# A change to a kernel

A Trainium2 kernel in raw Bass. Each change is traced through the code before it is run; then its result is given, and at the end why.

## The inputs

From the reference program:

~~~python
D_MODEL = 1024
BATCH = 1
SEQ = 2048
DEPTH = 1
CHUNK = 64
Q_BLOCK = 128
D_MIX = D_MODEL
DIFF_HEADS = 4
DIFF_QK_DIM = 64
DIFF_V_DIM = 2 * DIFF_QK_DIM
DIFF_WIDTH = DIFF_HEADS * DIFF_V_DIM
MLA_HEADS = 4
MLA_Q_RANK = 256
MLA_KV_RANK = 128
MLA_NOPE_DIM = 128
MLA_ROPE_DIM = 64
MLA_QK_DIM = MLA_NOPE_DIM + MLA_ROPE_DIM
MLA_V_DIM = 128
MLA_WIDTH = MLA_HEADS * MLA_V_DIM
ROPE_THETA = 10000.0
REL_BUCKETS = 32
REL_MAX_DIST = 128
RMS_EPS = 1e-6
NEG_INF = -1e30
COL_DIFF_Q = DIFF_HEADS * 2 * DIFF_QK_DIM
COL_DIFF_K = DIFF_HEADS * 2 * DIFF_QK_DIM
COL_DIFF_V = DIFF_WIDTH
COL_MLA_CQ = MLA_Q_RANK
COL_MLA_CKV = MLA_KV_RANK
COL_MLA_KR = MLA_ROPE_DIM
COL_GATE = D_MIX
IN_COLS = COL_DIFF_Q + COL_DIFF_K + COL_DIFF_V + COL_MLA_CQ + COL_MLA_CKV + COL_MLA_KR + COL_GATE
D_DN = 512
DN_HEADS = 4
DN_HEAD_DIM = 128
CONV_WIDTH = 4
D_ATT = 512
ATT_HEADS = 8
ATT_HEAD_DIM = 64
DILATED_PATTERNS = ((128, 1), (512, 4), (2048, 16))
N_BUCKETS = 32
MAX_DISTANCE = 2048
def setup_inputs(seed=0):
    out = dict(first_inputs(seed))
    for name, value in second_inputs(seed + 1).items():
        if name != "x":
            out[name + "_2"] = value
    return out
def setup_inputs(seed=0):
    import zlib
    import numpy as np
    out = dict(_drawn_inputs(seed))
    spreads = {}
    factors = {'rel_bias': 4.235,
     'ada_b': 4.332,
     'norm_g': 3.74,
     'diff_q_norm': 8.0,
     'diff_k_norm': 8.0,
     'diff_lambda': 8.0,
     'diff_sub_norm': 3.977,
     'mla_q_a_norm': 8.0,
     'mla_kv_a_norm': 8.0,
     'w_uq': 3.994,
     'w_uk': 4.279,
     'mla_q_norm': 8.0,
     'mla_k_norm': 8.0,
     'q_norm_w_2': 8.0,
     'k_norm_w_2': 8.0,
     'rel_bias_2': 14.494,
     'a_log_2': 3.899,
     'dt_bias_2': 3.282,
     'dn_norm_w_2': 6.566}
    for name, (base, spread) in spreads.items():
        noise = np.random.default_rng([zlib.crc32(name.encode()), seed]).standard_normal(out[name].shape)
        drawn = base * np.exp(spread * noise) if base else spread * noise
        out[name] = __import__('jax').numpy.asarray(drawn.astype(out[name].dtype))
    for name, factor in factors.items():
        out[name] = (out[name] * factor).astype(out[name].dtype)
    return out
~~~

## The kernel

This version passes the check below. Parts that the changes do not touch are left out, as marked.

~~~python
import math
from contextlib import ExitStack
import numpy as np
import concourse.bass as bass
from concourse import mybir
F32 = mybir.dt.float32
I32 = mybir.dt.int32
ALU = mybir.AluOpType
ACT = mybir.ActivationFunctionType
X_AXIS = mybir.AxisListType.X
P = 128
S = 2048
D = 1024
TILES = S // P
KD = D // P
# ... lines 16 to 18 left out
DIFF_HEADS, QK = 4, 64
MLA_HEADS, NOPE, ROPE = 4, 128, 64
MQK = NOPE + ROPE
HALF = ROPE // 2
Q_RANK, KV_RANK = 256, 128
BUCKETS = 32
BIAS_LEN = 3 * P
# ... lines 26 to 31 stand in the diff
    if isinstance(value, int) and value <= 0:
        return
    eng.wait_ge(sem, value)
# ... lines 35 to 42 left out
def is_tile(t, n):
    return isinstance(t, int) and t == n
class Chain:
    def __init__(self, eng, sem):
        self.eng, self.sem, self.base, self.count = eng, sem, 0, 0
# ... lines 48 to 58 left out
    def sb(self, name, shape, dt=F32):
        return self.ctx.enter_context(self.nc.sbuf_tensor(f"{self.name}_{name}", shape, dt))
    def ps(self, name, shape=(P, 512)):
        return self.ctx.enter_context(self.nc.psum_tensor(f"{self.name}_{name}", list(shape), F32))
    def sem(self, name):
        sem = self.ctx.enter_context(self.nc.semaphore(f"{self.name}_{name}", self.FIRST_SEM + len(self.sems)))
        self.sems.append(sem)
        return sem
# ... lines 67 to 222 left out
            link(dve.tensor_tensor(g["shift"][:, :], p_col[:, 0:KD], bcol[:, 0:KD], ALU.add))
            link(dve.tensor_tensor(scol[:, :], p_col[:, KD:2 * KD], bcol[:, KD:2 * KD], ALU.add))
            link(dve.scalar_tensor_tensor(g["gain"][:, :], scol[:, :], 1.0, gcol[:, :], ALU.add, ALU.mult))
            dve.wait_ge(s_gate, 1)
            link(dve.tensor_tensor(g["gate"][:, :], p_gate[:, :], bgate[:, :], ALU.add))
CHUNKS = {"c": (3 * 512, 448), "dq": (0, 512), "dk": (512, 512), "dv": (1024, 512),
# ... lines 229 to 231 left out
RING_NAMES = [n for n, _ in RING_ORDER]
RING = 4
def ring_slot(name, parity):
    return (len(RING_ORDER) * parity + RING_NAMES.index(name)) % RING
# ... lines 236 to 243 left out
def project_one(nc, g, a):
    with ExitStack() as ctx:
        m = Memory(nc, ctx, "p1")
        w_in = m.sb("w_in", [P, KD, IN_1])
        w_uq = m.sb("w_uq", [P, 2, MLA_HEADS * MQK])
        w_ukv = m.sb("w_ukv", [P, 2, 512])
        x_in = m.sb("x_in", [P, 2, D])
        xs = m.sb("xs", [P, 2, D])
        junk, junk_c = m.sb("junk", [P, 2, D]), m.sb("junk_c", [P, 384])
        hT = m.sb("hT", [P, 2, KD, P])
# ... lines 254 to 258 left out
        cT = m.sb("cT", [P, 3, P])
        kr = m.sb("kr", [P, 2, ROPE])
        pj = m.sb("pj", [P, 16, QK])
        sqd = m.sb("sqd", [P, 16, QK])
        pjn = m.sb("pjn", [P, 16, QK])
        qk = m.sb("qk", [P, 8, MQK])
# ... lines 265 to 278 left out
        p_x = [m.ps(f"p_x{i}", [P, 4, P]) for i in range(2)]
        ring = [m.ps(f"ring{i}") for i in range(RING)]
        p_t = [m.ps(f"p_t{i}", [P, 4, P]) for i in range(2)]
        s_w, s_g, s_x = m.sem("w"), m.sem("g"), [m.sem("x0"), m.sem("x1")]
        made = {n: m.sem("made_" + n) for n in RING_NAMES}
        used = {n: m.sem("used_" + n) for n in RING_NAMES}
        s_ssx, s_vx, s_rx, s_xs = (m.sem(x) for x in ("ssx", "vx", "rx", "xs"))
        s_xT, s_hA, s_hV = m.sem("xT"), m.sem("hA"), m.sem("hV")
        s_ssc, s_vc, s_rc = (m.sem(x) for x in ("ssc", "vc", "rc"))
        s_sqd, s_vd, s_rd, s_pjn = (m.sem(x) for x in ("sqd", "vd", "rd", "pjn"))
        s_qa, s_rot, s_sqq, s_vq, s_rq, s_qkn = (m.sem(x) for x in ("qa", "rot", "sqq", "vq", "rq", "qkn"))
        s_tm, s_te = m.sem("tm"), m.sem("te")
        o_d, o_q, o_v, o_vm, o_g = (m.sem(x) for x in ("o_d", "o_q", "o_v", "o_vm", "o_g"))
        s_sp = m.sem("sp")
# ... lines 293 to 381 left out
        def _(act):
            def stats_x(t, u):
                act.wait_ge(s_x[u], (t - u) * 8 + 16)
                wait_from(act, s_vx, t - 1)
                act.activation(junk[:, u, :], x_in[:, u, :], ACT.Square,
                               accum_out=ssx[:, u:u + 1]).then_inc(s_ssx, 1)
            def scale_x(t, u):
# ... lines 389 to 400 stand in the diff
            def body(t, u):
# ... lines 402 to 414 stand in the diff
                    act.wait_ge(made["c"], t + 1)
                    wait_from(act, s_vc, t)
                    c = ring[ring_slot("c", u)]
# ... lines 418 to 421 left out
                    wait_from(act, s_pjn, t)
                    chunk("dq", t, u, pj[:, 0:8, :].rearrange("p h d -> p (h d)"), ACT.Copy)
                    chunk("dk", t, u, pj[:, 8:16, :].rearrange("p h d -> p (h d)"), ACT.Copy)
                if not is_tile(t, 0):
                    wait_from(act, s_qkn, t - 1)
                    for j in range(2):
# ... lines 428 to 430 left out
                        act.activation(pe_raw[:, 2 * j:2 * j + 2, :], src[:, :, NOPE:MQK],
                                       ACT.Copy).then_inc(used[f"q{j}"], 1)
                    act.wait_ge(made["kn"], t)
                    act.activation(qk[:, 4:8, 0:NOPE], ring[ring_slot("kn", u)][:, :].rearrange(
                        "p (h d) -> p h d", h=4), ACT.Copy).then_inc(used["kn"], 1)
                    act.activation(pe_raw[:, 4:8, :], wide(kr[:, 1 - u, :], 1, 4), ACT.Copy).then_inc(s_qa, 1)
                    wait_from(act, o_vm, (t - 1) * 16)
                    act.wait_ge(made["vm"], t)
                    act.activation(st_vm[:, :], ring[ring_slot("vm", u)][:, :], ACT.Copy).then_inc(used["vm"], 1)
# ... lines 440 to 445 stand in the diff
            pairs(act, body)
            body(TILES, 0)
        @block.tensor
        def _(pe):
            def turn_bank(t, j, srcs, ready, value):
                pe.wait_ge(ready, value)
                wait_from(pe, s_te, t * 6 + j - 1)
                for n, src in enumerate(srcs):
                    last = pe.transpose(p_t[j % 2][:, n, :], src, g["ident"][:, :])
                last.then_inc(s_tm, 1)
            def free(name, t):
                other, tile = ring_before(name, t)
                wait_from(pe, used[other], tile + 1)
            def chunk(name, t, u):
                lo, n = CHUNKS[name]
                free(name, t)
                for k in range(KD):
# ... lines 463 to 511 stand in the diff
        def _(dve):
            def variance(dst, src, n, done):
                return dve.tensor_scalar(dst, src, 1.0 / n, EPS, ALU.mult, ALU.add).then_inc(done, 1)
            def evacuate(t, j, parts, stored=None, count=0):
# ... lines 516 to 518 left out
                for dst, src, gain in parts:
                    last = dve.tensor_scalar(dst, src, gain, None, ALU.mult)
                last.then_inc(s_te, 1)
# ... lines 522 to 539 stand in the diff
                    evacuate(t - 1, 1, [(st_d[:, 0], p_t[1][:, :, :], gq_d[:, 0:1])], o_d, 32)
                    evacuate(t - 1, 2, [(st_d[:, 1], p_t[0][:, :, :], gk_ds[:, 0:1])], o_d, 32)
                if not is_tile(t, TILES):
                    c = ring[ring_slot("c", u)]
# ... lines 544 to 558 left out
                if not is_tile(t, 0):
# ... lines 560 to 575 left out
                    dve.wait_ge(s_rq, t)
# ... lines 577 to 582 stand in the diff
                                        (st_p[:, 2:4], p_t[1][:, 2:4, :], gk_p[:, 0:1])], o_q, 64)
# ... lines 584 to 590 left out
def attention(nc, g, a, kind):
    diff = kind == "d"
# ... lines 593 to 604 left out
    with ExitStack() as ctx:
        m = Memory(nc, ctx, "a" + kind)
        qT, kT, v = (m.sb(x, [P, 2, S]) for x in ("qT", "kT", "v"))
# ... lines 608 to 610 left out
        else:
            bias = m.sb("bias", [P, DIFF_HEADS, 2 * P])
# ... lines 613 to 624 left out
        s_ld = [m.sem("ld0"), m.sem("ld1")]
        s_bias, s_mask, s_head, s_st = m.sem("bias"), m.sem("mask"), m.sem("head"), [m.sem("st0"), m.sem("st1")]
# ... lines 627 to 632 stand in the diff
            sp.wait_ge(s_oe, units * (h + 1) + 2)
            col0 = (0 if diff else 512) + P * h
# ... lines 635 to 637 left out
        def _(sp):
# ... lines 639 to 644 left out
            for h in range(4):
# ... lines 646 to 648 left out
                for dst, src in ((qT, "qT"), (kT, "kT")):
                    sp.dma_start(dst[:, u, :], a[src + ("_d" if diff else "_n")][h]).then_inc(s_ld[u], 16)
                sp.dma_start(v[:, u, :].rearrange("p (t d) -> p t d", d=P),
                             a["v_" + ("d" if diff else "m")][:, bass.ts(h, P)].rearrange(
                                 "(t p) d -> p t d", p=P)).then_inc(s_ld[u], 16)
                if not diff:
# ... lines 655 to 666 stand in the diff
                    body(j, u, j * 2 + u)
        @block.gpsimd
        def _(pool):
            if not diff:
# ... lines 671 to 673 left out
            else:
                pool.wait_ge(s_bias, 16 * DIFF_HEADS)
                pool.memset(bias[0:CHUNK, :, P + CHUNK:2 * P], NEG).then_inc(s_mask, 1)
# ... lines 677 to 776 left out
        def _(dve):
# ... lines 778 to 783 left out
            def head(j, u, h):
                adds = [0]
                def maximum(n, c):
                    i = ORDER[n]
                    for k in range(groups(i)):
# ... lines 789 to 792 left out
                        lo = max(0, (i - 1 if diff else i) * P - 512 * k)
                        if lo < keys:
                            first = 512 * k + lo - (i - 1) * P
# ... lines 796 to 845 left out
            ADDS = sum(maps * ((2 if i and i % GROUP == 0 else 1) if diff else 1) for i in ORDER)
            heads(dve, head)
def output(nc, g, a, layer):
# ... lines 849 to 855 stand in the diff
        if not first:
# ... lines 857 to 864 left out
        p_x = [[m.ps(f"p_x{i}{j}", [P, 4, P]) for i in range(2)] for j in range(2)]
        p_y = [m.ps(f"p_y{i}", [P, D]) for i in range(2)]
        s_w, s_sub, s_ld, s_x = m.sem("w"), m.sem("sub"), [m.sem("ld0"), m.sem("ld1")], [m.sem("x0"), m.sem("x1")]
        s_subs, s_sq, s_gs, s_ss, s_var, s_rs, s_nrm, s_mix = (
            m.sem(x) for x in ("subs", "sq", "gs", "ss", "var", "rs", "nrm", "mix"))
# ... lines 870 to 876 stand in the diff
        LOADS = 2 if first else 5
        @block.sync
        def _(sp):
            passed = lambda: sp.sem_inc(s_sub2, 1)
            def load(t, u):
                rows = bass.ds(t * P, P)
                if first:
                    sp.dma_start(raw[:, u, :], src[rows, :]).then_inc(s_ld[u], 16)
                    sp.dma_start(gate[:, u, :], a["g_1"][rows, :]).then_inc(s_ld[u], 16)
                else:
                    sp.dma_start(raw[:, u, 0:512], src[rows, 0:512]).then_inc(s_ld[u], 16)
                    sp.dma_start(gate[:, u, 512:D], a["gas"][rows, :]).then_inc(s_ld[u], 16)
                    for n in range(3):
                        sp.dma_start(ua[:, u, n, :, :].rearrange("p h x -> p (h x)"),
                                     a["u_att"][n, rows, :]).then_inc(s_ld[u], 16)
# ... lines 892 to 896 left out
# ... lines 897 to 907 stand in the diff
                    passed()
                    load(t + 2, u)
                if not isinstance(t, int) or 1 <= t < TILES - 1:
# ... lines 911 to 915 left out
# ... lines 916 to 922 stand in the diff
# ... lines 923 to 967 left out
        def _(pe):
            def turn(t, u):
# ... lines 970 to 972 left out
                for half, evacuated in ((0, s_eA), (1, s_eV)):
                    wait_from(pe, evacuated, t - 1)
                    for n in range(4):
                        last = pe.transpose(p_x[u][half][:, n, :], raw[:, u, bass.ts(4 * half + n, P)],
# ... lines 977 to 983 stand in the diff
# ... lines 984 to 986 left out
                for j in range(2):
                    for k in range(KD):
# ... lines 989 to 1049 left out
NAMES_2 = list(CHUNKS_2)
RING_2 = 3
# ... lines 1052 to 1054 left out
TURNS_2 = 8
# ... lines 1056 to 1065 stand in the diff
        cw = m.sb("cw", [P, TAPS, CH])
# ... lines 1067 to 1076 stand in the diff
        p_x = [m.ps(f"p_x{i}", [P, 4, P]) for i in range(2)]
        ring = [m.ps(f"ring{i}") for i in range(RING_2)]
        p_t = [m.ps(f"p_t{i}", [P, 4, P]) for i in range(2)]
        s_g, s_x = m.sem("g"), [m.sem("x0"), m.sem("x1")]
        made = {n: m.sem("made_" + n) for n in NAMES_2}
        used = {n: m.sem("used_" + n) for n in NAMES_2}
        s_ssx, s_vx, s_rx, s_xs = (m.sem(x) for x in ("ssx", "vx", "rx", "xs"))
        s_xT, s_hA, s_hV = m.sem("xT"), m.sem("hA"), m.sem("hV")
        s_sqd, s_vd, s_rd, s_pjn = (m.sem(x) for x in ("sqd", "vd", "rd", "pjn"))
        s_tm, s_te, s_tap, s_tail, s_silu = (m.sem(x) for x in ("tm", "te", "tap", "tail", "silu"))
        o_a, o_dn, o_v, o_z, o_g = (m.sem(x) for x in ("o_a", "o_dn", "o_v", "o_z", "o_g"))
        s_sp, s_red, s_gs = m.sem("sp"), m.sem("red"), m.sem("gs")
# ... lines 1089 to 1150 left out
        def _(act):
            def stats_x(t, u):
                act.wait_ge(s_x[u], (t - u) * 8 + 16)
                wait_from(act, s_vx, t)
                act.activation(junk[:, :], x_in[:, u, :], ACT.Square,
                               accum_out=ssx[:, u:u + 1]).then_inc(s_ssx, 1)
# ... lines 1157 to 1166 stand in the diff
                act.activation(dst, ring[NAMES_2.index(name) % RING_2][:, 0:n], func).then_inc(used[name], 1)
            def body(t, u):
# ... lines 1169 to 1180 stand in the diff
                    wait_from(act, s_tm, (t - 1) * TURNS_2 + 3)
                    for n in range(3):
                        chunk(f"cv{n}", t, ct[:, bass.ts(n, 512)], ACT.Copy)
                    wait_from(act, s_pjn, t)
                    wait_from(act, s_sqd, t)
                    chunk("aq", t, pj[:, 0:8, :].rearrange("p h d -> p (h d)"), ACT.Copy)
                    chunk("ak", t, pj[:, 8:16, :].rearrange("p h d -> p (h d)"), ACT.Copy)
                if not is_tile(t, 0):
                    act.wait_ge(s_tap, t * TAPS)
                    act.activation(y[:, :, :], y[:, :, :], ACT.Silu).then_inc(s_silu, 1)
# ... lines 1191 to 1196 stand in the diff
                    chunk("ga", t, st_g[:, :], ACT.Silu)
                    chunk("ba", t, g["ba"][:, bass.ds(t, 1), :].rearrange("p o n -> p (o n)"), ACT.Copy)
# ... lines 1199 to 1201 left out
        def _(pe):
            def turn_bank(t, j, srcs, ready, value):
                pe.wait_ge(ready, value)
                wait_from(pe, s_te, t * TURNS_2 + j - 1)
                for n, src in enumerate(srcs):
                    last = pe.transpose(p_t[j % 2][:, n, :], src, g["ident"][:, :])
                last.then_inc(s_tm, 1)
            def chunk(name, t, u):
                lo, n = CHUNKS_2[name]
                at = NAMES_2.index(name)
# ... lines 1212 to 1244 stand in the diff
        def _(dve):
            def evacuate(t, j, dst, gain=None, stored=None, count=0):
# ... lines 1247 to 1250 left out
                if gain is None:
                    dve.tensor_copy(dst, src).then_inc(s_te, 1)
                else:
                    dve.tensor_scalar(dst, src, gain, None, ALU.mult).then_inc(s_te, 1)
            dve.memset(cc[:, :, 0:TAPS - 1], 0.0).then_inc(s_tail, 1)
# ... lines 1256 to 1274 stand in the diff
                        evacuate(t - 1, j, cc[:, 4 * j:4 * j + 4, TAPS - 1:])
                    evacuate(t - 1, 3, st_a[:, 0], gqs[:, 0:1], o_a, 32)
                    evacuate(t - 1, 4, st_a[:, 1], gk[:, 0:1], o_a, 32)
                    dve.wait_ge(s_te, (t - 1) * TURNS_2 + 3)
# ... lines 1279 to 1291 left out
                if not is_tile(t, TILES):
# ... lines 1293 to 1295 left out
                    dve.wait_ge(s_red, t + 1)
# ... lines 1297 to 1302 stand in the diff
                        evacuate(t - 1, j, dst, None, o_dn, 16)
# ... lines 1304 to 1308 left out
def delta(nc, g, a):
    with ExitStack() as ctx:
        m = Memory(nc, ctx, "dn")
        H = DN_HEADS
# ... lines 1313 to 1323 left out
        kn, kb, qn, qd, gcw = (sm(x, H, P) for x in ("kn", "kb", "qn", "qd", "gcw"))
# ... lines 1325 to 1334 left out
        p_tb, p_u, p_t1, p_x, p_xt, p_w, p_o, p_s = (m.ps(x, [P, H, P]) for x in (
# ... lines 1336 to 1342 stand in the diff
        (s_A, s_AT, s_QK, s_a1, s_x0, s_atd, s_qks, s_atm, s_t1, s_t1e, s_xm, s_x, s_u, s_wm, s_uv, s_wT) = (
            m.sem(x) for x in ("A", "AT", "QK", "a1", "x0", "atd", "qks", "atm", "t1", "t1e", "xm", "x", "u",
# ... lines 1345 to 1351 left out
        at = lambda ap, t: ap[:, bass.ds(t, 1), :].rearrange("p o h -> p (o h)")
        heads = lambda ap: ap.rearrange("p (h d) -> p h d", d=P)
# ... lines 1354 to 1356 left out
        def _(sp):
            passed = lambda: sp.sem_inc(s_sp, 1)
            def load(t, u):
                sp.dma_start(qkv[:, u, :], a["dn_tok"][bass.ds(t * P, P), :]).then_inc(s_ld[u], 16)
            load(0, 0)
            load(1, 1)
            sp.dma_start(masks[:, :, :], a["delta_masks"].rearrange("n p x -> p n x")).then_inc(s_c, 16)
# ... lines 1364 to 1369 stand in the diff
                    passed()
# ... lines 1371 to 1373 left out
                if full(t):
# ... lines 1375 to 1377 left out
                    sp.dma_start(zs[:, u, :], a["zs"][bass.ds(t * P, P), :]).then_inc(s_lz[u], 16)
# ... lines 1379 to 1382 left out
                                 y[:, :, :].rearrange("p h d -> p (h d)")).then_inc(o_y, 16)
# ... lines 1384 to 1389 stand in the diff
                pool.wait_ge(s_ld[u], (t - u) * 8 + 16)
                wait_from(pool, s_ss, t)
                qk = heads(qkv[:, u, 0:1024])
                pool.tensor_tensor(sqk[:, :, :], qk, qk, ALU.mult).then_inc(s_sqk, 1)
# ... lines 1394 to 1632 left out
        def _(dve):
            link = Chain(dve, s_ch)
            dve.wait_ge(s_c, 16 * CONSTS)
            link(dve.tensor_tensor(xa[:, :, :], g["ba"][:, :, H:2 * H], wide(dtb[:, :], 1, TILES), ALU.add))
# ... lines 1637 to 1732 left out
            def output(t):
                dve.wait_ge(s_in, t + 1)
                dve.wait_ge(s_oi, t + 1)
                wait_from(dve, s_on, t)
                dve.tensor_tensor(oo[:, :, :], oi[:, :, :], p_w[:, :, :], ALU.add).then_inc(s_o, 1)
# ... lines 1738 to 1790 left out
RUNS = [(0, True, TILES - 1, 1), (0, False, 1, 1), (1, True, 4, 3), (1, False, 4, 1), (2, False, 16, 1)]
# ... lines 1792 to 1798 stand in the diff
        probs = m.sb("probs", [P, HALVES, PER_HALF, 2 * P])
        pT = m.sb("pT", [P, HALVES, PER_HALF, 2 * P])
        stat = m.sb("stat", [P, HALVES, PER_HALF, 2])
        ost = m.sb("ost", [P, HALVES, PER_HALF, ROW])
# ... lines 1803 to 1809 stand in the diff
        s_qs, s_S, s_add, s_ng, s_exp, s_T, s_eA, s_eV, s_st, s_O, s_o, s_out = (two(x) for x in (
            "qs", "S", "add", "ng", "exp", "T", "eA", "eV", "st", "O", "o", "out"))
        s_sp, s_pp, s_gp = m.sem("sp"), m.sem("pp"), m.sem("gp")
# ... lines 1813 to 1828 left out
        def run_all(eng, turn, before=None, each=None):
# ... lines 1830 to 1848 left out
        HEAD_OF_SLOT = [0, 2, 1, 3]
# ... lines 1850 to 1857 stand in the diff
                r = DILATIONS[pattern]
                for n in range(TILES // r) if r > 1 else [0]:
                    src = a["av"].rearrange("(n p) d -> p n d", p=P) if r == 1 else \
                        a["av"][n * P * r:(n + 1) * P * r, :].rearrange("(p r) d -> p r d", r=r)
# ... lines 1862 to 1942 left out
        def _(act):
            def turn(run, own, last, nxt, seq):
                K = P * keys(run)
                for hh in range(HALVES):
# ... lines 1947 to 1950 left out
                    if own is not None:
# ... lines 1952 to 1954 left out
                        for h in range(PER_HALF):
                            last_e = act.activation(probs[:, hh, h, 0:K], p_s[hh][:, h, 0:K], ACT.Exp,
                                                    bias=stat[:, hh, HEAD_OF_SLOT[h], 1:2],
# ... lines 1958 to 1988 left out
# ... lines 1989 to 1995 stand in the diff
                r, back = DILATIONS[RUNS[run][0]], int(RUNS[run][1])
                n, rho = place(run, *own)
                for hh in range(HALVES):
# ... lines 1999 to 2001 left out
                    pool.tensor_copy(ks[:, hh, :, 0:P * keys(run)],
                                     tokens(kT[:, 2 * hh:2 * hh + 2, :], r, n, rho, back)).then_inc(s_qs[hh], 1)
            run_all(pool, turn)
def constants():
# ... lines 2006 to 2018 left out
    at = np.arange(BIAS_LEN)
# ... lines 2020 to 2058 left out
def program(nc, a):
    for name, shape in SCRATCH.items():
        a[name] = nc.dram_tensor(name, shape, F32).ap()
    with ExitStack() as ctx:
        keep = {"ident": [P, P], "neghalf": [P, 32], "shift": [P, KD], "gain": [P, KD], "gate": [P, D],
                "neglam": [P, 1], "ba": [P, TILES, 8]}
        g = {n: ctx.enter_context(nc.sbuf_tensor(n + "_keep", s, F32)) for n, s in keep.items()}
        with nc.sbuf_tensor("cos_keep", [P, TILES, HALF], F32) as g["cos"], \
                nc.sbuf_tensor("sin_keep", [P, TILES, HALF], F32) as g["sin"]:
# ... lines 2068 to 2079 stand in the diff
    import concourse.bacc as _bacc
# ... lines 2081 to 2093 left out
~~~

## The check

Each version is built for the chip and then run in the instruction-level simulator with its race detector on. The run must end, and the outputs must be finite and agree with the reference within bounds. A version can fail by a data race, a semaphore race, a deadlock, NaN or inf, wrong values, a read of memory that it has not written, or a refusal by the build. The simulator fills memory that was never written with NaN and refuses most reads of bytes that still belong to an earlier tile.

## Change 1, to the kernel above

~~~diff
--- before.py
+++ after.py
@@ -26,6 +26,7 @@
 LAM_INIT = 0.8 - 0.6 * math.exp(-0.3 * 0)
 IN_1 = 3008
 IN_2 = 4104
+EARLY = 3
 ATT_HEADS = 8
 DILATIONS = (1, 4, 16)
 def wait_from(eng, sem, value):
@@ -389,12 +390,20 @@
                 act.wait_ge(s_rx, t + 1)
                 wait_from(act, s_xT, (t - 1) * 2)
                 act.activation(xs[:, u, :], x_in[:, u, :], ACT.Copy, scale=rx[:, u:u + 1]).then_inc(s_xs, 1)
+            def half_h(t, u):
+                act.wait_ge(s_xT, t * 2 + 1)
+                wait_from(act, made["g1"], t - 1)
+                for k in range(4):
+                    last = act.activation(hT[:, u, k, :], p_x[0][:, k, :], ACT.Identity,
+                                          scale=g["gain"][:, k:k + 1], bias=g["shift"][:, k:k + 1])
+                last.then_inc(s_hA, 1)
             stats_x(0, 0)
             scale_x(0, 0)
             act.wait_ge(s_g, 16 * len(gains))
             act.activation(gq_ns[:, :], gq_n[:, :], ACT.Copy, scale=MQK ** -0.5)
             act.activation(gq_ps[:, :], gq_p[:, :], ACT.Copy, scale=MQK ** -0.5)
             act.activation(gk_ds[:, :], gk_d[:, :], ACT.Copy, scale=QK ** -0.5).then_inc(s_gs, 1)
+            half_h(0, 0)
             def chunk(name, t, u, dst, func):
                 act.wait_ge(made[name], t + 1)
                 act.activation(dst, ring[ring_slot(name, u)][:, 0:512], func).then_inc(used[name], 1)
@@ -402,13 +411,6 @@
                 more = not isinstance(t, int) or t + 1 < TILES
                 if more:
                     stats_x(t + 1, 1 - u)
-                if not is_tile(t, TILES):
-                    act.wait_ge(s_xT, t * 2 + 1)
-                    wait_from(act, made["g1"], t - 1)
-                    for k in range(4):
-                        last = act.activation(hT[:, u, k, :], p_x[0][:, k, :], ACT.Identity,
-                                              scale=g["gain"][:, k:k + 1], bias=g["shift"][:, k:k + 1])
-                    last.then_inc(s_hA, 1)
                 if more:
                     scale_x(t + 1, 1 - u)
                 if not is_tile(t, TILES):
@@ -440,6 +442,8 @@
                 if not is_tile(t, TILES):
                     wait_from(act, o_v, t * 16)
                     chunk("dv", t, u, st_v[:, :], ACT.Copy)
+                    if more:
+                        half_h(t + 1, 1 - u)
                     wait_from(act, o_g, t * 16)
                     chunk("g0", t, u, st_g[:, 0:512], ACT.Silu)
                     chunk("g1", t, u, st_g[:, 512:D], ACT.Silu)
@@ -463,49 +467,63 @@
                     last = pe.matmul(ring[ring_slot(name, u)][:, 0:n], hT[:, u, k, :], w_in[:, k, lo:lo + n],
                                      start=(k == 0), stop=(k == KD - 1))
                 last.then_inc(made[name], 1)
+            def turn_x(t, u):
+                pe.wait_ge(s_xs, t + 1)
+                for half, evacuated in ((0, s_hA), (1, s_hV)):
+                    wait_from(pe, evacuated, t)
+                    for n in range(4):
+                        k = 4 * half + n
+                        last = pe.transpose(p_x[half][:, n, :], xs[:, u, bass.ts(k, P)], g["ident"][:, :])
+                    last.then_inc(s_xT, 1)
+            def turn_heads(t, j):
+                turn_bank(t, j, [pjn[:, 8 * (j - 1) + 2 * n:8 * (j - 1) + 2 * n + 2, :].rearrange(
+                    "p c d -> p (c d)") for n in range(4)], s_pjn, t + 1)
+            def latents(t, turn_of, u):
+                pe.wait_ge(s_te, t * 6 + 1)
+                for j in range(2):
+                    free(f"q{j}", turn_of)
+                    for k in range(2):
+                        last = pe.matmul(ring[ring_slot(f"q{j}", u)][:, 0:384], cT[:, k, :],
+                                         w_uq[:, k, 384 * j:384 * j + 384], start=(k == 0), stop=(k == 1))
+                    last.then_inc(made[f"q{j}"], 1)
+                for n, name in enumerate(("kn", "vm")):
+                    free(name, turn_of)
+                    pe.matmul(ring[ring_slot(name, u)][:, :], cT[:, 2, :], w_ukv[:, n, :],
+                              start=True, stop=True).then_inc(made[name], 1)
+            turn_x(0, 0)
             def body(t, u):
-                main = not is_tile(t, TILES)
-                if main:
-                    pe.wait_ge(s_xs, t + 1)
-                    for half, evacuated in ((0, s_hA), (1, s_hV)):
-                        wait_from(pe, evacuated, t)
-                        for n in range(4):
-                            k = 4 * half + n
-                            last = pe.transpose(p_x[half][:, n, :], xs[:, u, bass.ts(k, P)], g["ident"][:, :])
-                        last.then_inc(s_xT, 1)
-                if not is_tile(t, 0):
+                main, behind = not is_tile(t, TILES), not is_tile(t, 0)
+                if behind:
                     turn_bank(t - 1, 0, [cn[:, bass.ts(n, P)] for n in range(3)], used["c"], t)
-                    for j in (1, 2):
-                        heads = [pjn[:, 8 * (j - 1) + 2 * n:8 * (j - 1) + 2 * n + 2, :].rearrange(
-                            "p c d -> p (c d)") for n in range(4)]
-                        turn_bank(t - 1, j, heads, s_pjn, t)
                 if main:
                     pe.wait_ge(s_hA, t + 1)
                     pe.wait_ge(s_hV, t + 1)
                     if is_tile(t, 0):
                         pe.wait_ge(s_w, 16 * W_DMAS)
-                    for name in ("c", "dq", "dk"):
-                        chunk(name, t, u)
-                if not is_tile(t, 0):
-                    pe.wait_ge(s_te, (t - 1) * 6 + 1)
-                    for j in range(2):
-                        free(f"q{j}", t)
-                        for k in range(2):
-                            last = pe.matmul(ring[ring_slot(f"q{j}", u)][:, 0:384], cT[:, k, :],
-                                             w_uq[:, k, 384 * j:384 * j + 384], start=(k == 0), stop=(k == 1))
-                        last.then_inc(made[f"q{j}"], 1)
-                    for n, name in enumerate(("kn", "vm")):
-                        free(name, t)
-                        pe.matmul(ring[ring_slot(name, u)][:, :], cT[:, 2, :], w_ukv[:, n, :],
-                                  start=True, stop=True).then_inc(made[name], 1)
+                    chunk("c", t, u)
+                if behind:
+                    turn_heads(t - 1, 1)
                 if main:
-                    for name in ("dv", "g0", "g1"):
-                        chunk(name, t, u)
-                if not is_tile(t, 0):
+                    chunk("dq", t, u)
+                if behind:
+                    turn_heads(t - 1, 2)
+                if main:
+                    chunk("dk", t, u)
+                if behind:
+                    latents(t - 1, t, u)
+                if main:
+                    chunk("dv", t, u)
+                    if not is_tile(t, TILES - 1):
+                        turn_x(t + 1, 1 - u)
+                    chunk("g0", t, u)
+                if behind:
                     for j, h0 in ((3, 0), (4, 4)):
                         turn_bank(t - 1, j, [qkn_n[:, h0 + n, :] for n in range(4)], s_qkn, t)
+                if main:
+                    chunk("g1", t, u)
+                if behind:
                     turn_bank(t - 1, 5, [qkn_p[:, 2 * n:2 * n + 2, :].rearrange("p h d -> p (h d)")
-                                           for n in range(4)], s_qkn, t)
+                                         for n in range(4)], s_qkn, t)
             pairs(pe, body)
             body(TILES, 0)
         @block.vector
@@ -522,18 +540,20 @@
             dve.wait_ge(s_ssx, 1)
             variance(vx[:, 0:1], ssx[:, 0:1], D, s_vx)
             dve.wait_ge(s_gs, 1)
+            def half_h(t, u):
+                dve.wait_ge(s_xT, t * 2 + 2)
+                wait_from(dve, made["g1"], t - 1)
+                for k in range(4, 8):
+                    last = dve.tensor_scalar(hT[:, u, k, :], p_x[1][:, k - 4, :], g["gain"][:, k:k + 1],
+                                             g["shift"][:, k:k + 1], ALU.mult, ALU.add)
+                last.then_inc(s_hV, 1)
+            half_h(0, 0)
             def body(t, u):
-                if not isinstance(t, int) or t + 1 < TILES:
+                more = not isinstance(t, int) or t + 1 < TILES
+                if more:
                     dve.wait_ge(s_ssx, t + 2)
                     wait_from(dve, s_rx, t)
                     variance(vx[:, 1 - u:2 - u], ssx[:, 1 - u:2 - u], D, s_vx)
-                if not is_tile(t, TILES):
-                    dve.wait_ge(s_xT, t * 2 + 2)
-                    wait_from(dve, made["g1"], t - 1)
-                    for k in range(4, 8):
-                        last = dve.tensor_scalar(hT[:, u, k, :], p_x[1][:, k - 4, :], g["gain"][:, k:k + 1],
-                                                 g["shift"][:, k:k + 1], ALU.mult, ALU.add)
-                    last.then_inc(s_hV, 1)
                 if not is_tile(t, 0):
                     evacuate(t - 1, 0, [(cT[:, n, :], p_t[0][:, n, :], gain) for n, gain in enumerate(
                         (g_cq[:, 0:1], g_cq[:, 1:2], g_ckv[:, 0:1]))])
@@ -577,6 +597,9 @@
                     dve.tensor_tensor(qkn_n[:, :, :], qk[:, :, 0:NOPE], wide(rq[:, :], 2, NOPE), ALU.mult)
                     dve.tensor_tensor(qkn_p[:, :, :], qk[:, :, NOPE:MQK], wide(rq[:, :], 2, ROPE),
                                       ALU.mult).then_inc(s_qkn, 1)
+                if more:
+                    half_h(t + 1, 1 - u)
+                if not is_tile(t, 0):
                     evacuate(t - 1, 3, [(st_n[:, 0], p_t[1][:, :, :], gq_ns[:, 0:1])], o_q, 64)
                     evacuate(t - 1, 4, [(st_n[:, 1], p_t[0][:, :, :], gk_n[:, 0:1])], o_q, 64)
                     evacuate(t - 1, 5, [(st_p[:, 0:2], p_t[1][:, 0:2, :], gq_ps[:, 0:1]),
@@ -627,6 +650,7 @@
         s_made, s_exp, s_add, s_mp, s_nm = (m.sem(x) for x in ("made", "exp", "add", "mp", "nm"))
         s_ls, s_rl, s_ratio, s_coef, s_comb = (m.sem(x) for x in ("ls", "rl", "ratio", "coef", "comb"))
         s_tm, s_te, s_pv, s_oe = m.sem("tm"), [m.sem("te0"), m.sem("te1")], m.sem("pv"), m.sem("oe")
+        s_next = m.sem("next")
         LOADS = 3 if diff else 5
         block = m.block()
         def store_head(sp, h):
@@ -655,12 +679,19 @@
                     for dst, src in ((qp, "qT_p"), (kp, "kT_p")):
                         half = bass.ts(u, ROPE)
                         sp.dma_start(dst[half, :], a[src][h // 2, half, :]).then_inc(s_ld[u], 16)
+                if not diff and h == 1:
+                    for k in range(KD):
+                        sp.dma_start(g["w_out"][:, k, :], a["w_out"][0, bass.ts(k, P), :]).then_inc(s_next, 16)
+                    for k in range(EARLY):
+                        sp.dma_start(g["w_in_2a"][:, k, :], a["w_in_2"][0, bass.ts(k, P), :]).then_inc(s_next, 16)
                 if h >= 2:
                     store_head(sp, h - 2)
             for h in (2, 3):
                 store_head(sp, h)
             for u in range(2):
                 sp.wait_ge(s_st[u], 16 * 3)
+            if not diff:
+                sp.wait_ge(s_next, 16 * (KD + EARLY))
         def heads(eng, body):
             with eng.Fori(0, 2) as j:
                 for u in range(2):
@@ -849,7 +880,7 @@
     first = layer == 1
     with ExitStack() as ctx:
         m = Memory(nc, ctx, f"o{layer}")
-        w = m.sb("w", [P, KD, D])
+        w = g["w_out"] if first else m.sb("w", [P, KD, D])
         raw, gate, xin = m.sb("raw", [P, 2, D]), m.sb("gate", [P, 2, D]), m.sb("xin", [P, 2, D])
         sub, subs = m.sb("sub", [P, P]), m.sb("subs", [P, P])
         sq = m.sb("sq", [P, 512])
@@ -870,7 +901,6 @@
         s_lat, s_T, s_eA, s_eV, s_y, s_gt, s_res = (m.sem(x) for x in ("lat", "T", "eA", "eV", "y", "gt", "res"))
         s_out, s_sub2, s_next = [m.sem("out0"), m.sem("out1")], m.sem("passed"), m.sem("next")
         block = m.block()
-        w_dram = a["w_out" if first else "w_out_2"]
         src = a["attn" if first else "mix_2"]
         x_src = a["x"][0] if first else a["x1"]
         dst = a["x1"] if first else a["out"][0]
@@ -897,11 +927,12 @@
             load_x(1, 1)
             if first:
                 sp.dma_start(sub[:, :], a["diff_sub_norm"][0].partition_broadcast(P)).then_inc(s_sub, 16)
-            for k in range(KD):
-                sp.dma_start(w[:, k, :], w_dram[0, bass.ts(k, P), :]).then_inc(s_w, 16)
-            if first:
+                for k in range(EARLY, KD):
+                    sp.dma_start(g["w_in_2b"][:, k - EARLY, :],
+                                 a["w_in_2"][0, bass.ts(k, P), :]).then_inc(s_next, 16)
+            else:
                 for k in range(KD):
-                    sp.dma_start(g["w_in_2"][:, k, :], a["w_in_2"][0, bass.ts(k, P), :]).then_inc(s_next, 16)
+                    sp.dma_start(w[:, k, :], a["w_out_2"][0, bass.ts(k, P), :]).then_inc(s_w, 16)
             def body(t, u):
                 if not isinstance(t, int) or t + 2 < TILES:
                     sp.wait_ge(s_T, t * 2 + 2)
@@ -916,7 +947,7 @@
                 sp.dma_start(dst[bass.ds(t * P, P), :], xin[:, u, :]).then_inc(s_out[u], 16)
             pairs(sp, body)
             if first:
-                sp.wait_ge(s_next, 16 * KD)
+                sp.wait_ge(s_next, 16 * (KD - EARLY))
             for u in range(2):
                 sp.wait_ge(s_out[u], 16 * TILES // 2)
         @block.gpsimd
@@ -977,7 +1008,8 @@
                                             g["ident"][:, :])
                     last.then_inc(s_T, 1)
             turn(0, 0)
-            pe.wait_ge(s_w, 16 * KD)
+            if not first:
+                pe.wait_ge(s_w, 16 * KD)
             def body(t, u):
                 if not isinstance(t, int) or t + 1 < TILES:
                     turn(t + 1, 1 - u)
@@ -1056,10 +1088,12 @@
 def project_two(nc, g, a):
     with ExitStack() as ctx:
         m = Memory(nc, ctx, "p2")
-        w_in = g["w_in_2"]
-        x_in = m.sb("x_in", [P, 2, D])
-        junk = m.sb("junk", [P, D])
-        hT = m.sb("hT", [P, 2, KD, P])
+        w_in = lambda k: g["w_in_2a"][:, k, :] if k < EARLY else g["w_in_2b"][:, k - EARLY, :]
+        room = g["w_out"]
+        x_in, junk = room[:, 0:2, :], room[:, 2, :]
+        hT = room[:, 3:5, :].rearrange("p u (k q) -> p u k q", q=P)
+        st_a = room[:, 5, :].rearrange("p (n c q) -> p n c q", n=2, q=P)
+        pj, pjn = (room[:, n, :].rearrange("p (h d) -> p h d", d=QK) for n in (6, 7))
         ssx, vx, rx = m.sb("ssx", [P, 2]), m.sb("vx", [P, 2]), m.sb("rx", [P, 2])
         ssd, vd, rd = m.sb("ssd", [P, 16]), m.sb("vd", [P, 16]), m.sb("rd", [P, 16])
         norm = m.sb("norm", [P, KD])
@@ -1067,10 +1101,7 @@
         ct = m.sb("ct", [P, CONV])
         cc = m.sb("cc", [P, CH, P + TAPS - 1])
         y = m.sb("y", [P, CH, P])
-        pj = m.sb("pj", [P, 16, QK])
         sqd = m.sb("sqd", [P, 16, QK])
-        pjn = m.sb("pjn", [P, 16, QK])
-        st_a = m.sb("st_a", [P, 2, 4, P])
         st_dn = m.sb("st_dn", [P, CONV])
         st_v, st_z, st_g = (m.sb(x, [P, 512]) for x in ("st_v", "st_z", "st_g"))
         gq, gk, gqs = m.sb("gq", [P, 1]), m.sb("gk", [P, 1]), m.sb("gqs", [P, 1])
@@ -1157,10 +1188,17 @@
             def scale_x(t, u):
                 act.wait_ge(s_rx, t + 1)
                 act.activation(x_in[:, u, :], x_in[:, u, :], ACT.Copy, scale=rx[:, u:u + 1]).then_inc(s_xs, 1)
+            def half_h(t, u):
+                act.wait_ge(s_xT, t * 2 + 1)
+                wait_from(act, made["ba"], t - 1)
+                for k in range(4):
+                    last = act.activation(hT[:, u, k, :], p_x[0][:, k, :], ACT.Copy, scale=norm[:, k:k + 1])
+                last.then_inc(s_hA, 1)
             stats_x(0, 0)
             scale_x(0, 0)
             act.wait_ge(s_g, 16 * len(gains))
             act.activation(gqs[:, :], gq[:, :], ACT.Copy, scale=QK ** -0.5).then_inc(s_gs, 1)
+            half_h(0, 0)
             def chunk(name, t, dst, func):
                 act.wait_ge(made[name], t + 1)
                 n = CHUNKS_2[name][1]
@@ -1169,12 +1207,6 @@
                 more = not isinstance(t, int) or t + 1 < TILES
                 if more:
                     stats_x(t + 1, 1 - u)
-                if not is_tile(t, TILES):
-                    act.wait_ge(s_xT, t * 2 + 1)
-                    wait_from(act, made["ba"], t - 1)
-                    for k in range(4):
-                        last = act.activation(hT[:, u, k, :], p_x[0][:, k, :], ACT.Copy, scale=norm[:, k:k + 1])
-                    last.then_inc(s_hA, 1)
                 if more:
                     scale_x(t + 1, 1 - u)
                 if not is_tile(t, TILES):
@@ -1191,6 +1223,8 @@
                 if not is_tile(t, TILES):
                     wait_from(act, o_v, t * 16)
                     chunk("av", t, st_v[:, :], ACT.Copy)
+                    if more:
+                        half_h(t + 1, 1 - u)
                     wait_from(act, o_z, t * 16)
                     chunk("z", t, st_z[:, :], ACT.Silu)
                     wait_from(act, o_g, t * 16)
@@ -1212,33 +1246,39 @@
                 before = at - RING_2
                 wait_from(pe, used[NAMES_2[before]], t + 1 if before >= 0 else t)
                 for k in range(KD):
-                    last = pe.matmul(ring[at % RING_2][:, 0:n], hT[:, u, k, :], w_in[:, k, lo:lo + n],
+                    last = pe.matmul(ring[at % RING_2][:, 0:n], hT[:, u, k, :], w_in(k)[:, lo:lo + n],
                                      start=(k == 0), stop=(k == KD - 1))
                 last.then_inc(made[name], 1)
+            def turn_x(t, u):
+                pe.wait_ge(s_xs, t + 1)
+                for half, evacuated in ((0, s_hA), (1, s_hV)):
+                    wait_from(pe, evacuated, t)
+                    for n in range(4):
+                        k = 4 * half + n
+                        last = pe.transpose(p_x[half][:, n, :], x_in[:, u, bass.ts(k, P)], g["ident"][:, :])
+                    last.then_inc(s_xT, 1)
+            def turn_back(t, j):
+                if j < 3:
+                    turn_bank(t, j, [ct[:, bass.ts(4 * j + n, P)] for n in range(4)], used[f"cv{j}"], t + 1)
+                elif j < 5:
+                    turn_bank(t, j, [pjn[:, 8 * (j - 3) + 2 * n:8 * (j - 3) + 2 * n + 2, :].rearrange(
+                        "p c d -> p (c d)") for n in range(4)], s_pjn, t + 1)
+                else:
+                    turn_bank(t, j, [y[:, 4 * (j - 5) + n, :] for n in range(4)], s_silu, t + 1)
+            AFTER = {"cv0": (0,), "cv1": (1, 2), "cv2": (3,), "aq": (4,), "av": (5,), "z": (6,), "ga": (7,)}
+            turn_x(0, 0)
             def body(t, u):
-                main = not is_tile(t, TILES)
-                if main:
-                    pe.wait_ge(s_xs, t + 1)
-                    for half, evacuated in ((0, s_hA), (1, s_hV)):
-                        wait_from(pe, evacuated, t)
-                        for n in range(4):
-                            k = 4 * half + n
-                            last = pe.transpose(p_x[half][:, n, :], x_in[:, u, bass.ts(k, P)], g["ident"][:, :])
-                        last.then_inc(s_xT, 1)
-                if not is_tile(t, 0):
-                    for j in range(3):
-                        turn_bank(t - 1, j, [ct[:, bass.ts(4 * j + n, P)] for n in range(4)], used[f"cv{j}"], t)
-                    for j in (3, 4):
-                        turn_bank(t - 1, j, [pjn[:, 8 * (j - 3) + 2 * n:8 * (j - 3) + 2 * n + 2, :].rearrange(
-                            "p c d -> p (c d)") for n in range(4)], s_pjn, t)
-                if main:
-                    pe.wait_ge(s_hA, t + 1)
-                    pe.wait_ge(s_hV, t + 1)
-                    for name in NAMES_2:
+                for name in NAMES_2:
+                    if not is_tile(t, TILES):
+                        if name == "cv0":
+                            pe.wait_ge(s_hA, t + 1)
+                            pe.wait_ge(s_hV, t + 1)
                         chunk(name, t, u)
-                if not is_tile(t, 0):
-                    for j in range(5, 8):
-                        turn_bank(t - 1, j, [y[:, 4 * (j - 5) + n, :] for n in range(4)], s_silu, t)
+                        if name == "av" and not is_tile(t, TILES - 1):
+                            turn_x(t + 1, 1 - u)
+                    if not is_tile(t, 0):
+                        for j in AFTER.get(name, ()):
+                            turn_back(t - 1, j)
             pairs(pe, body)
             body(TILES, 0)
         @block.vector
@@ -1256,19 +1296,20 @@
             dve.wait_ge(s_ssx, 1)
             dve.tensor_scalar(vx[:, 0:1], ssx[:, 0:1], 1.0 / D, EPS, ALU.mult, ALU.add).then_inc(s_vx, 1)
             dve.wait_ge(s_gs, 1)
+            def half_h(t, u):
+                dve.wait_ge(s_xT, t * 2 + 2)
+                wait_from(dve, made["ba"], t - 1)
+                for k in range(4, 8):
+                    last = dve.tensor_scalar(hT[:, u, k, :], p_x[1][:, k - 4, :], norm[:, k:k + 1], None,
+                                             ALU.mult)
+                last.then_inc(s_hV, 1)
+            half_h(0, 0)
             def body(t, u):
                 if not isinstance(t, int) or t + 1 < TILES:
                     dve.wait_ge(s_ssx, t + 2)
                     wait_from(dve, s_rx, t)
                     dve.tensor_scalar(vx[:, 1 - u:2 - u], ssx[:, 1 - u:2 - u], 1.0 / D, EPS,
                                       ALU.mult, ALU.add).then_inc(s_vx, 1)
-                if not is_tile(t, TILES):
-                    dve.wait_ge(s_xT, t * 2 + 2)
-                    wait_from(dve, made["ba"], t - 1)
-                    for k in range(4, 8):
-                        last = dve.tensor_scalar(hT[:, u, k, :], p_x[1][:, k - 4, :], norm[:, k:k + 1], None,
-                                                 ALU.mult)
-                    last.then_inc(s_hV, 1)
                 if not is_tile(t, 0):
                     dve.wait_ge(s_tail, t)
                     for j in range(3):
@@ -1297,6 +1338,8 @@
                     dve.tensor_scalar(vd[:, :], ssd[:, :], 1.0 / QK, EPS, ALU.mult, ALU.add).then_inc(s_vd, 1)
                     dve.wait_ge(s_rd, t + 1)
                     dve.tensor_tensor(pjn[:, :, :], pj[:, :, :], wide(rd[:, :], 2, QK), ALU.mult).then_inc(s_pjn, 1)
+                if not isinstance(t, int) or t + 1 < TILES:
+                    half_h(t + 1, 1 - u)
                 if not is_tile(t, 0):
                     for j in range(5, 8):
                         dst = st_dn[:, bass.ts(j - 5, 512)].rearrange("p (c d) -> p c d", c=4)
@@ -1336,7 +1379,7 @@
             "p_tb", "p_u", "p_t1", "p_x", "p_xt", "p_w", "p_o", "p_s"))
         (s_gsel, s_c, s_ch, s_exp1, s_gd, s_gc, s_gcs, s_gl, s_gls, s_tab, s_sp, s_S, s_z) = (m.sem(x) for x in (
             "gsel", "c", "ch", "exp1", "gd", "gc", "gcs", "gl", "gls", "tab", "sp", "S", "z"))
-        s_ld, s_lz = [m.sem("ld0"), m.sem("ld1")], [m.sem("lz0"), m.sem("lz1")]
+        s_ld, s_lz, s_next = [m.sem("ld0"), m.sem("ld1")], [m.sem("lz0"), m.sem("lz1")], m.sem("next")
         (s_sqk, s_ss, s_va, s_rn, s_cf, s_cf2, s_ew, s_ewp, s_gcw, s_R, s_tmp, s_dec, s_tb, s_tbe) = (
             m.sem(x) for x in ("sqk", "ss", "va", "rn", "cf", "cf2", "ew", "ewp", "gcw", "R", "tmp", "dec",
                                "tb", "tbe"))
@@ -1364,6 +1407,8 @@
             sp.dma_start(dtb[:, :], a["dt_bias_2"][0].partition_broadcast(P)).then_inc(s_c, 16)
             sp.dma_start(alog[:, :], a["a_log_2"][0].partition_broadcast(P)).then_inc(s_c, 16)
             sp.dma_start(nw[:, :], a["dn_norm_w_2"][0].partition_broadcast(P)).then_inc(s_c, 16)
+            for name in ("aq", "ak"):
+                sp.dma_start(g[name][:, :, :], a[name].rearrange("c p s -> p c s")).then_inc(s_next, 16)
             def body(t, u):
                 if exists(t + 2):
                     sp.wait_ge(s_ew, t * 2 + 2)
@@ -1384,6 +1429,7 @@
             pairs(sp, body)
             body(TILES, 0)
             sp.wait_ge(o_y, 16 * TILES)
+            sp.wait_ge(s_next, 32)
         @block.gpsimd
         def _(pool):
             def squares(t, u):
@@ -1792,7 +1838,7 @@
 def dilated(nc, g, a):
     with ExitStack() as ctx:
         m = Memory(nc, ctx, "da")
-        qT, kT = m.sb("qT", [P, 4, S]), m.sb("kT", [P, 4, S])
+        qT, kT = g["aq"], g["ak"]
         v = m.sb("v", [P, 2, TILES, 512])
         bias = m.sb("bias", [P, 2, ATT_HEADS, 2 * P])
         qs, ks = m.sb("qs", [P, HALVES, 2, P]), m.sb("ks", [P, HALVES, 2, 2 * P])
@@ -1803,7 +1849,6 @@
         p_s = [m.ps(f"p_s{i}", [P, PER_HALF, 2 * P]) for i in range(HALVES)]
         p_t = m.ps("p_t", [P, PER_HALF, 2 * P])
         p_o = [m.ps(f"p_o{i}", [P, PER_HALF, ATT_DIM]) for i in range(HALVES)]
-        s_qk = m.sem("qk")
         s_v = [m.sem(f"v{i}") for i in range(3)]
         s_b = [m.sem(f"b{i}") for i in range(3)]
         two = lambda name: [m.sem(f"{name}{i}") for i in range(HALVES)]
@@ -1850,8 +1895,6 @@
         @block.sync
         def _(sp):
             passed = lambda: sp.sem_inc(s_sp, 1)
-            sp.dma_start(qT[:, :, :], a["aq"].rearrange("c p s -> p c s")).then_inc(s_qk, 16)
-            sp.dma_start(kT[:, :, :], a["ak"].rearrange("c p s -> p c s")).then_inc(s_qk, 16)
             rows = a["bias_rows"].rearrange("n p l -> n (p l)")
             L = BIAS_LEN - 1
             def load(pattern):
@@ -1989,7 +2032,6 @@
         @block.gpsimd
         def _(pool):
             passed = lambda: pool.sem_inc(s_gp, 1)
-            pool.wait_ge(s_qk, 32)
             def turn(run, own, last, nxt, seq):
                 if own is None:
                     return
@@ -2068,12 +2110,16 @@
             setup(nc, g, a)
             project_one(nc, g, a)
         attention(nc, g, a, "d")
-        attention(nc, g, a, "m")
-        with nc.sbuf_tensor("w_in_2_keep", [P, KD, IN_2], F32) as g["w_in_2"]:
-            output(nc, g, a, 1)
-            project_two(nc, g, a)
-        delta(nc, g, a)
-        dilated(nc, g, a)
+        with nc.sbuf_tensor("w_in_2a_keep", [P, EARLY, IN_2], F32) as g["w_in_2a"], \
+                nc.sbuf_tensor("w_out_keep", [P, KD, D], F32) as g["w_out"]:
+            attention(nc, g, a, "m")
+            with nc.sbuf_tensor("w_in_2b_keep", [P, KD - EARLY, IN_2], F32) as g["w_in_2b"]:
+                output(nc, g, a, 1)
+                project_two(nc, g, a)
+        with nc.sbuf_tensor("aq_keep", [P, 4, S], F32) as g["aq"], \
+                nc.sbuf_tensor("ak_keep", [P, 4, S], F32) as g["ak"]:
+            delta(nc, g, a)
+            dilated(nc, g, a)
         output(nc, g, a, 2)
 def kernel(**inputs):
     import numpy as _np
~~~

### Trace

1. Hunks in order.
 - `EARLY = 3`.
 - project_one ACT: `half_h` (hT[:, u, 0:4], p_x[0], s_hA) is called for tile 0 up front and for t+1 after "dv".
 - project_one PE: `turn_x` (xs, p_x, s_xT) moves to after "dv"; p_t turns are spread between chunks.
 - project_one DVE: `half_h` (hT[:, u, 4:8], p_x[1], s_hV) moves to before evacuation 3.
 - attention: `s_next`; DMAs of w_out and w_in_2 rows 0..2 at h == 1, not for "d".
 - output: w becomes `g["w_out"]` for layer 1; s_w stays for layer 2; w_in_2b rows 3..7.
 - project_two: six buffers become views of w_out; same ACT, PE and DVE moves; `AFTER` table.
 - delta loads aq and ak; dilated drops s_qk and its loads. program: nested tensors.

2. project_one, p_x and hT reuse. Could `turn_x(t + 1, 1 - u)` overwrite p_x before both readers finish tile t? It waits `wait_from(pe, evacuated, t)` with t+1, so s_hA and s_hV must be t+1, which means halves 0..t are evacuated. At t=0 the values are 1 and 1, from `half_h(0, 0)`. Writing hT[1-u] for t+1 waits made["g1"] >= t, so tile t-1's last chunk, the final reader of that slot, has completed. At t=0 the value is 0 and returns. At t=15 `more` is false, and PE skips through `is_tile(t, TILES - 1)`. Counts agree: 32 increments of s_xT, 16 each of s_hA and s_hV. Closed.

3. xs: `scale_x(t+1)` waits s_xT >= 2t, which is turn_x(t-1), the last reader of slot 1-u. `turn_x(t+1)` waits s_xs >= t+2, met at the start of ACT body t. Neither depends on the later part of that body.

4. project_one, cycle search, middle tile t=5. The ring order is left out; ACT's printed order is c, dq, dk, q0, q1, kn, vm, dv, g0, g1, and PE makes them in that order before and after.
 - PE: turn 0 of tile 4, chunk c (slot of vm from the turn before), turn 1, dq (dv of tile 4), turn 2, dk (g0 of tile 4).
 - Turn 1 waits s_te >= 24 and turn 2 waits 25, so only evacuation 0 of tile 4, whose transpose came first.
 - DVE evacuates 0, 1, 2, then handles the c variance. q1 needs used["c"] of tile 5, which DVE raises after that variance; the variance needs ACT's c of tile 5, and it follows evacuation 2, which needs turn 2, already behind PE.
 - kn needs dq, vm needs dk, dv needs q0; all are ACT steps before its `half_h(6)`.
 - ACT `half_h(6)` waits s_xT >= 13, given by turn_x(6) right after dv; DVE's waits 14.
 - Turn 4 waits s_te >= 27, evacuation 3, which DVE reaches after `half_h(6)`; turn 3 comes before turn 4. No cycle.

5. Was an ordering lost with the old position of the turns? cn(t) is written after made["c"] >= t+1, and turn 0 of t-1 still precedes chunk c on PE; the Trainium skill states matmuls complete in program order. pjn(t) is written by DVE after its evacuations 1 and 2 of t-1, which need turns 1 and 2. cT is rewritten only by evacuation 0, whose transpose follows the previous `latents` on PE. qkn is rewritten after evacuations 3..5 of the tile before. Each reader is covered.

6. project_two, ct. ACT waits `(t - 1) * TURNS_2 + 3` on s_tm before writing ct. Does PE reach three turns without needing ACT's cv0(t)? The ring of 3 gives cv0 the slot of z(t-1), cv1 that of ga(t-1), cv2 that of ba(t-1) (negative index, value t). Turns 0, 1, 2 are issued after cv0 and cv1, so only tile t-1 uses are needed. Turn 2 waits s_te >= 8(t-1)+1, evacuation 0, at the start of DVE's body. Good.

7. Rest of project_two at t=5. aq needs used["cv0"] of tile 5, available since s_tm reaches 35. Turn 4 follows aq; DVE's evacuations 3 and 4 precede the lines at 1279, so the taps come after PE's turns 3 and 4, both of which precede turn 5 on PE. av needs cv2; turn_x(6) needs s_xs >= 7, set early. Turn 5 needs s_silu >= 5, which ACT gives after "ak". Turn 6 waits s_te >= 37 (evacuations 0..4), turn 7 waits 38, evacuation 5, which follows DVE `half_h(6)`, needing turn_x(6) and made["ba"] of tile 4. s_red depends on aq and ak, both made. The final body(TILES) runs turns 0..7 of tile 15 with used counts 16. No cycle, and the turn order is unchanged, so s_tm values keep their meaning.

8. Views. Rows 0..1 x_in, 2 junk, 3..4 hT, 5 st_a (2*4*128=1024), 6 pj, 7 pjn (16*64=1024): disjoint, eight rows. Each rearrange splits a contiguous free dimension and dim 0 stays partitions. junk[:, :], st_a[:, 0] and pj slices keep their rank. `w_in(k)[:, lo:lo+n]` picks rows 0..2 from 2a and 0..4 from 2b.

9. Who writes w_out and w_in_2a? Eight and three DMAs during attention "m", and `sp.wait_ge(s_next, 16 * (KD + EARLY))`=176 equals their total. Output reads w_out and project_two reads w_in_2a in later blocks, as w_in_2 already crossed from output to project_two. Layer 1 waits 80 for five rows. Layer 2 still loads w and waits 128. Is `room` still being read as weights when project_two writes it? Its only reader is output 1's PE, finished in the earlier block. aq and ak DRAM are stored in project_two; delta waits 32 for its two loads before dilated's Pool copies, so dropping s_qk leaves the read ordered.

10. Space. In output 1 the sum is unchanged: 49248+82080=131328 for w_in_2, 32768 for w. project_two loses 32768 of its own and holds 32768. dilated is equal. Attention "m" gains 82016 bytes and delta 65536; their other buffers are partly left out, so the totals cannot be formed. One semaphore more in attention and in delta is small beside the 256 on the core, of which some are reserved.

11. Operands: Pool copies SBUF to SBUF, DVE and ACT read PSUM, PE transposes SBUF. half_h in project_two reads norm after s_g (ACT) and after s_gs (DVE). All are legal.

12. Weighing. No fault follows from the printed lines. The riskiest new access is `turn_x(t + 1)` writing p_x in mid-tile, closed by `wait_from(pe, evacuated, t)`; next is the ct rewrite, closed by the s_tm wait. The remaining doubt is the attention "m" and delta space. The forecast is a pass.

Verdict before the run: it passes the check (chance of passing: 86 in 100).

### Result

The version passed the check.

## Why change 1 passed

A near version read memory that it had not written, or went out of bounds:

~~~text
RuntimeError: Attempt to read data for sbuf tensor w_in_2b_o (id: 128) accessed memory that's potentially conflicting with
  - p2_cc (line 61, 
~~~

From that version to this one:

~~~diff
--- before.py
+++ after.py
@@ -1090,7 +1090,9 @@
         m = Memory(nc, ctx, "p2")
         w_in = lambda k: g["w_in_2a"][:, k, :] if k < EARLY else g["w_in_2b"][:, k - EARLY, :]
-        x_in = m.sb("x_in", [P, 2, D])
-        junk = m.sb("junk", [P, D])
-        hT = m.sb("hT", [P, 2, KD, P])
+        room = g["w_out"]
+        x_in, junk = room[:, 0:2, :], room[:, 2, :]
+        hT = room[:, 3:5, :].rearrange("p u (k q) -> p u k q", q=P)
+        st_a = room[:, 5, :].rearrange("p (n c q) -> p n c q", n=2, q=P)
+        pj, pjn = (room[:, n, :].rearrange("p (h d) -> p h d", d=QK) for n in (6, 7))
         ssx, vx, rx = m.sb("ssx", [P, 2]), m.sb("vx", [P, 2]), m.sb("rx", [P, 2])
         ssd, vd, rd = m.sb("ssd", [P, 16]), m.sb("vd", [P, 16]), m.sb("rd", [P, 16])
@@ -1100,8 +1102,5 @@
         cc = m.sb("cc", [P, CH, P + TAPS - 1])
         y = m.sb("y", [P, CH, P])
-        pj = m.sb("pj", [P, 16, QK])
         sqd = m.sb("sqd", [P, 16, QK])
-        pjn = m.sb("pjn", [P, 16, QK])
-        st_a = m.sb("st_a", [P, 2, 4, P])
         st_dn = m.sb("st_dn", [P, CONV])
         st_v, st_z, st_g = (m.sb(x, [P, 512]) for x in ("st_v", "st_z", "st_g"))
@@ -2112,10 +2111,10 @@
             project_one(nc, g, a)
         attention(nc, g, a, "d")
-        with nc.sbuf_tensor("w_in_2a_keep", [P, EARLY, IN_2], F32) as g["w_in_2a"]:
-            with nc.sbuf_tensor("w_out_keep", [P, KD, D], F32) as g["w_out"]:
-                attention(nc, g, a, "m")
-                with nc.sbuf_tensor("w_in_2b_o", [P, KD - EARLY, IN_2], F32) as g["w_in_2b"]:
-                    output(nc, g, a, 1)
-            project_two(nc, g, a)
+        with nc.sbuf_tensor("w_in_2a_keep", [P, EARLY, IN_2], F32) as g["w_in_2a"], \
+                nc.sbuf_tensor("w_out_keep", [P, KD, D], F32) as g["w_out"]:
+            attention(nc, g, a, "m")
+            with nc.sbuf_tensor("w_in_2b_keep", [P, KD - EARLY, IN_2], F32) as g["w_in_2b"]:
+                output(nc, g, a, 1)
+                project_two(nc, g, a)
         with nc.sbuf_tensor("aq_keep", [P, 4, S], F32) as g["aq"], \
                 nc.sbuf_tensor("ak_keep", [P, 4, S], F32) as g["ak"]:
~~~

The most fragile place is the life of `g["w_in_2b"]`. `output` for layer 1 fills it by DMA, and the matmuls of `project_two` read it through `w_in(k)` for k of 3 and above, so it must stay allocated across both calls. The line `with nc.sbuf_tensor("w_in_2b_keep", [P, KD - EARLY, IN_2], F32) as g["w_in_2b"]:` encloses `output(nc, g, a, 1)` and `project_two(nc, g, a)`.

In the near version the block of `w_in_2b_o` held only `output`, and `project_two` ran after it had closed. Its own tensors could then take those bytes: the message names a read of `w_in_2b_o` that potentially conflicts with `p2_cc`, the `cc` buffer of `project_two`. The rule, from the message and the code's context managers, is that a tensor's bytes are its own only inside its `with` block.

Keeping `w_in_2b` and `w_out` both open through `project_two` is paid for by the views of `room`: `x_in`, `junk`, `hT`, `st_a`, `pj` and `pjn` occupy the eight rows of `w_out`, whose last reader as weights is the layer 1 `output`. The early transposes stay ordered by `wait_from(pe, evacuated, t)`.

On a chip. No chip run of this version is shown, and a pass in the simulator leaves that open.

The trace in hindsight. The forecast was right. Step 9 decided it by following the writers and readers of `w_out` and the two parts of `w_in_2`, with step 8 on the disjoint rows; but it covered the life of `w_in_2b` only with "as w_in_2 already crossed from output to project_two" and did not quote the `with` nesting that the near version broke. One reading in step 4 is false: the wait of turn 4, `s_te` at 27, counts evacuations 0 to 2 of tile 4, and it is turn 5, waiting for 28, that needs evacuation 3. Its conclusion of no cycle stands, since turn 3 and `turn_x(6)` both come before turn 5 on PE. Steps 4 to 7 lean partly on left-out lines: the project_one ring order, evacuation waits and taps. The space doubt of step 10 for attention "m" and `delta` is settled for the build by the pass.

To carry over. When a tensor filled in one function is read in the next, check that its `with` block encloses both calls, and when other buffers become views of it, check that its last reader has finished before their first write.
